# A change to a kernel

A Trainium2 kernel in Tile. Each change is traced through the code before it is run; then its result is given, and at the end why.

## The inputs

From the reference program:

~~~python
D_MODEL = 1024
BATCH = 1
SEQ = 2048
DEPTH = 1
DEC_BATCH = 1
DEC_SEQ = 32
PAST_LEN = 256
CHUNK = 64
BAND_CHUNKS = 8
A_WINDOW = BAND_CHUNKS * CHUNK
N_HEADS_A = 8
HEAD_DIM_A = 64
WIDTH_A = N_HEADS_A * HEAD_DIM_A
REL_CLIP = 256
N_HEADS_B = 4
KEY_DIM_B = 64
VAL_DIM_B = 128
WIDTH_BK = N_HEADS_B * KEY_DIM_B
WIDTH_BV = N_HEADS_B * VAL_DIM_B
GATE_RANK = 16
GATE_TAU = 16.0
GLA_BLOCK = 16
N_MEM = 256
N_HEADS_MEM = 4
HEAD_DIM_MEM = D_MODEL // N_HEADS_MEM
D_FF = -(-(8 * D_MODEL) // (3 * 256)) * 256
MIX_WIDTH = WIDTH_A + WIDTH_BV
IN_SIZES = (WIDTH_A, WIDTH_A, WIDTH_A, WIDTH_BK, WIDTH_BK, WIDTH_BV, GATE_RANK, WIDTH_BV)
IN_OFFSETS = tuple(int(v) for v in np.cumsum(IN_SIZES)[:-1])
IN_WIDTH = sum(IN_SIZES)
EPS = 1e-6
kernel_name = "hybrid_chunkband_gla_stream_step"
_drawn_inputs = setup_inputs
def setup_inputs(seed: int = 0) -> dict:
    key = jax.random.key(seed)
    ks = iter(jax.random.split(key, 40))
    nrm = lambda shape, scale: jax.random.normal(next(ks), shape, jnp.float32) * scale
    gain = lambda shape: 1.0 + nrm(shape, 0.05)
    a_keep = min(A_WINDOW, PAST_LEN)
    L = DEPTH
    return {
        "x_prompt": nrm((BATCH, SEQ, D_MODEL), 1.0),
        "x_sample": nrm((DEC_BATCH, DEC_SEQ, D_MODEL), 1.0),
        "mem_prompt": nrm((BATCH, N_MEM, D_MODEL), 1.0),
        "cache_a_k": nrm((L, DEC_BATCH, a_keep, N_HEADS_A, HEAD_DIM_A), 1.0),
        "cache_a_v": nrm((L, DEC_BATCH, a_keep, N_HEADS_A, HEAD_DIM_A), 1.0),
        "state_gla": nrm((L, DEC_BATCH, N_HEADS_B, KEY_DIM_B, VAL_DIM_B), 1.0),
        "cache_mem_k": nrm((L, DEC_BATCH, N_MEM, N_HEADS_MEM, HEAD_DIM_MEM), 1.0),
        "cache_mem_v": nrm((L, DEC_BATCH, N_MEM, N_HEADS_MEM, HEAD_DIM_MEM), 1.0),
        "g_pre_mix": gain((L, D_MODEL)),
        "w_in": nrm((L, D_MODEL, IN_WIDTH), D_MODEL ** -0.5),
        "rel_bias": nrm((L, N_HEADS_A, 2 * REL_CLIP + 1), 0.2),
        "w_alpha2": nrm((L, GATE_RANK, WIDTH_BK), GATE_RANK ** -0.5),
        "b_alpha": nrm((L, WIDTH_BK), 0.1),
        "g_gla_out": gain((L, WIDTH_BV)),
        "w_o": nrm((L, MIX_WIDTH, D_MODEL), MIX_WIDTH ** -0.5),
        "g_post_mix": gain((L, D_MODEL)),
        "g_pre_mem": gain((L, D_MODEL)),
        "g_mem": gain((L, D_MODEL)),
        "w_mq": nrm((L, D_MODEL, D_MODEL), D_MODEL ** -0.5),
        "w_mk": nrm((L, D_MODEL, D_MODEL), D_MODEL ** -0.5),
        "w_mv": nrm((L, D_MODEL, D_MODEL), D_MODEL ** -0.5),
        "w_mo": nrm((L, D_MODEL, D_MODEL), D_MODEL ** -0.5),
        "g_post_mem": gain((L, D_MODEL)),
        "g_pre_ffn": gain((L, D_MODEL)),
        "w_ffn_gate": nrm((L, D_MODEL, D_FF), D_MODEL ** -0.5),
        "w_ffn_up": nrm((L, D_MODEL, D_FF), D_MODEL ** -0.5),
        "w_ffn_down": nrm((L, D_FF, D_MODEL), D_FF ** -0.5),
        "g_post_ffn": gain((L, D_MODEL)),
    }
def setup_inputs(seed=0):
    import zlib
    import numpy as np
    out = dict(_drawn_inputs(seed))
    spreads = {}
    factors = {}
    for name, (base, spread) in spreads.items():
        noise = np.random.default_rng([zlib.crc32(name.encode()), seed]).standard_normal(out[name].shape)
        drawn = base * np.exp(spread * noise) if base else spread * noise
        out[name] = __import__('jax').numpy.asarray(drawn.astype(out[name].dtype))
    for name, factor in factors.items():
        out[name] = (out[name] * factor).astype(out[name].dtype)
    return out
~~~

## The kernel

This version passes the check below. Parts that the changes do not touch are left out, as marked.

~~~python
from contextlib import ExitStack
from functools import partial
import concourse.bass as bass
import concourse.tile as tile
from concourse import mybir
from concourse._compat import with_exitstack
F32 = mybir.dt.float32
F32R = mybir.dt.float32r
AF = mybir.ActivationFunctionType
ALU = mybir.AluOpType
AX = mybir.AxisListType
PSUM = bass.MemoryType.PSUM
DRAM = bass.MemoryType.DRAM
P = 128
D = 1024
KT = D // P
TP = 2048
TS = 32
T = TP + TS
HA = 8
HB = 4
NMEM = 256
DFF = 2816
NF = DFF // P
EPS = 1e-6
BIG = 1.0e30
def even_split(total, cap):
    n = -(-total // cap)
    base = (total // n) // 2 * 2
    out = [base] * n
    left = total - base * n
    i = 0
    while left > 0:
        out[i] += 2
        left -= 2
        i += 1
    return out
@with_exitstack
def encoder_step(ctx, tc, ins, outs):
    nc = tc.nc
    PE, ACT, DVE, POOL, SP = nc.tensor, nc.scalar, nc.vector, nc.gpsimd, nc.sync
    ACT.preload_act_table_set("natural_log_exp_and_others")
    cpool = ctx.enter_context(tc.tile_pool(name="cpool", bufs=1))
# ... lines 44 to 63 stand in the diff
            flip[0] += 1
            lo_eng = lo_set[0][flip[0] % len(lo_set[0])]
        lo_eng.tensor_tensor(out=lo, in0=src, in1=hi.bitcast(F32), op=ALU.subtract)
    def rstd_of(pool, ps_ap, n, count, name, bufs=2):
        r = pool.tile([P, n], F32, tag="rstd", name=name, bufs=bufs)
        ACT.activation(r, ps_ap, AF.Ln, bias=eps_t, scale=1.0 / count)
        ACT.activation(r, r, AF.Exp, scale=-0.5)
        return r
    def norm_fm(pool, pspool, xs, n, name, tag="dense"):
        acc = pool.tile([P, n], F32, tag="nacc", name=name + "_acc")
        for k in range(KT):
            if k == 0:
                ACT.activation(acc, xs[k], AF.Square)
            else:
                sq = pool.tile([P, n], F32, tag="nsq", name=f"{name}_sq{k}")
                ACT.activation(sq, xs[k], AF.Square)
                (POOL if k % 2 else DVE).tensor_tensor(out=acc, in0=acc, in1=sq, op=ALU.add)
        ps = pspool.tile([P, 512], F32, tag=tag, name=name + "_ps")
        PE.matmul(ps[:, :n], lhsT=ones, rhs=acc, start=True, stop=True)
        return rstd_of(pool, ps[:, :n], n, D, name + "_r")
    def apply_split(pool, xs, g, r, n, dst, name):
        for k in range(KT):
            hf = pool.tile([P, n], F32, tag="hf", name=f"{name}_hf{k}")
            DVE.scalar_tensor_tensor(out=hf, in0=xs[k], scalar=g[:, k : k + 1], in1=r, op0=ALU.mult, op1=ALU.mult)
            hi, lo = dst[k]
            split(hi, lo, hf, POOL)
    def w_piece(wp, src, name, lo_eng=None):
        kk, m = src.shape[1], src.shape[2]
        with tc.high_priority(offset=PRI):
            raw = wp.tile([P, 512], F32, tag="wraw", name=name + "_r")[:, : kk * m].rearrange("p (k m) -> p k m", k=kk)
            SP.dma_start(raw, src)
# ... lines 95 to 99 left out
    def load_w(wp, src, c0, width, name, lo_eng=None):
        kk = 512 // max(width, 128)
        res = []
        for k0 in range(0, KT, kk):
            v = src[k0 * P : (k0 + kk) * P, c0 : c0 + width].rearrange("(k p) m -> p k m", p=P)
# ... lines 105 to 107 left out
    def mm3(ps, parts, first=True, last=True):
# ... lines 109 to 111 left out
        for i, (a, b) in enumerate(seq):
            PE.matmul(ps, lhsT=a, rhs=b, start=first and i == 0, stop=last and i == len(seq) - 1)
    BLK = [(0, 512), (512, 512), (1024, 512), (1536, 544)]
    NB = len(BLK)
    x0d = [dpool.tile([D, n], F32, name=f"x0d{b}") for b, (_, n) in enumerate(BLK)]
    hd = [dpool.tile([D, n], F32, name=f"hd{b}") for b, (_, n) in enumerate(BLK)]
    qad = [[dpool.tile([P, n], F32, name=f"qad{b}_{c}") for c in range(4)] for b, (_, n) in enumerate(BLK)]
    kad = [[dpool.tile([P, 2, n], F32, name=f"kad{b}_{c}") for c in range(4)] for b, (_, n) in enumerate(BLK)]
    vad = [[dpool.tile([n, 256], F32, name=f"vad{b}_{c}") for c in range(2)] for b, (_, n) in enumerate(BLK)]
    qbd = [[dpool.tile([P, n], F32, name=f"qbd{b}_{c}") for c in range(2)] for b, (_, n) in enumerate(BLK)]
    kbd = [[dpool.tile([P, n], F32, name=f"kbd{b}_{c}") for c in range(2)] for b, (_, n) in enumerate(BLK)]
    glow = [dpool.tile([16, n], F32, name=f"glow{b}") for b, (_, n) in enumerate(BLK)]
    vrd = [[dpool.tile([n, 256], F32, name=f"vrd{b}_{c}") for c in range(4)] for b, (_, n) in enumerate(BLK)]
    od = [dpool.tile([D, n], F32, name=f"od{b}") for b, (_, n) in enumerate(BLK)]
    x1d = [dpool.tile([D, n], F32, name=f"x1d{b}") for b, (_, n) in enumerate(BLK)]
    h1d = [dpool.tile([D, n], F32, name=f"h1d{b}") for b, (_, n) in enumerate(BLK)]
    hmd = dpool.tile([D, NMEM], F32, name="hmd")
    mkd = dpool.tile([D, NMEM], F32, name="mkd")
    mvd = dpool.tile([NMEM, D], F32, name="mvd")
    CB = [(i * 416, 416) for i in range(5)]
    h2d = [dpool.tile([D, n], F32, name=f"h2d{b}") for b, (_, n) in enumerate(CB)]
    x2d = [dpool.tile([D, n], F32, name=f"x2d{b}") for b, (_, n) in enumerate(CB)]
    biasd = dpool.tile([HA, 768], F32, name="biasd")
    nbd = dpool.tile([HA, P, 640], F32, name="nbd")
    def pieces(blocks, t0, t1):
        res = []
        for b, (s, n) in enumerate(blocks):
            lo, hi = max(t0, s), min(t1, s + n)
            if lo < hi:
# ... lines 141 to 192 stand in the diff
                raw = sp.tile([P, 544], F32, tag="hr", name=f"{name}_r{k}")[:, :n]
                SP.dma_start(raw, src[k * P : (k + 1) * P, :])
                m_ = mp.tile([P, 2, 544], F32R, tag="mov", name=f"{name}_{k}")
                split(m_[:, 0, :n], m_[:, 1, :n], raw)
                mv.append(m_)
            return mv
        def split_k(ks, kraw):
            for e in range(2):
                own, oth = slice(e * 64, e * 64 + 64), slice(64 - e * 64, 128 - e * 64)
                ACT.copy(ks[own, e], kraw[own])
                DVE.tensor_tensor(out=ks[oth, e], in0=kraw[own], in1=ks[own, e].bitcast(F32), op=ALU.subtract)
        def proj(b, mv):
            s, n = BLK[b]
            chunks = even_split(n, 512)
            tiles = [(i * P, P) for i in range(n // P)] + ([(n // P * P, n % P)] if n % P else [])
            def fm(col, mw, dst, sc, name):
                w = load_w(wp, win, col, mw, name)
                st = sp.tile([P, 544], F32, tag="st", name=name + "_st")
                c0 = 0
                for ci, cn in enumerate(chunks):
                    ps = pd.tile([P, 512], F32, tag="dense", name=f"{name}_ps{ci}")
                    mm3(ps[:mw, :cn], [(w[k], (mv[k][:, 0, c0 : c0 + cn], mv[k][:, 1, c0 : c0 + cn])) for k in range(KT)])
                    if sc is None:
                        DVE.tensor_copy(st[:mw, c0 : c0 + cn], ps[:mw, :cn])
                    else:
                        ACT.mul(st[:mw, c0 : c0 + cn], ps[:mw, :cn], sc)
                    c0 += cn
                if dst is not None:
                    SP.dma_start(dst, st[:mw, :n])
                return st
            def k_out(st, cc):
                for j in range(5):
                    w_ = P if j < 4 else TS
                    pst = pd.tile([P, 512], F32, tag="dense", name=f"kst{cc}_{j}")
                    PE.transpose(pst[:w_, :P], st[:, j * P : j * P + w_], ident)
                    ko = sp.tile([P, 256], F32, tag="stt", name=f"ko{cc}_{j}")[:, :P]
                    DVE.tensor_copy(ko[:w_], pst[:w_, :P])
# ... lines 230 to 233 left out
            def tm(col, dst, name, out_c=None):
                w = load_w(wp, win, col, 256, name)
                for ti, (t, tn) in enumerate(tiles):
                    ps = pd.tile([P, 512], F32, tag="dense", name=f"{name}_ps{ti}")
                    mm3(ps[:tn, :256], [((mv[k][:, 0, t : t + tn], mv[k][:, 1, t : t + tn]), w[k]) for k in range(KT)])
                    st = sp.tile([P, 256], F32, tag="stt", name=f"{name}_st{ti}")
                    (ACT.copy if ti % 2 else DVE.tensor_copy)(st[:tn], ps[:tn, :256])
                    SP.dma_start(dst[t : t + tn], st[:tn])
                    if out_c is not None:
                        if tn == P:
                            SP.dma_start(outs["a_v_p"][0, 0].rearrange("t h d -> t (h d)")[t : t + P, out_c : out_c + 256], st)
                        else:
                            SP.dma_start(outs["a_v_s"][0, 0].rearrange("t h d -> t (h d)")[:, out_c : out_c + 256], st[:TS])
            last = b == NB - 1
            def keys(c):
                st = fm(512 + c * P, P, None, None, f"wka{b}_{c}")
                kst = sp.tile([P, 2, 544], F32R, tag="kst", name=f"ks{b}_{c}", bufs=1)
                split_k(kst[:, :, :n], st[:, :n])
                SP.dma_start(kad[b][c], kst[:, :, :n].bitcast(F32))
                if last:
                    k_out(st, c * P)
            items = []
            for half in range(2):
                for c in (2 * half, 2 * half + 1):
                    items.append(partial(fm, c * P, P, qad[b][c], -0.125, f"wqa{b}_{c}"))
                    items.append(partial(keys, c))
                items.append(partial(tm, 1024 + half * 256, vad[b][half], f"wva{b}_{half}", half * 256 if last else None))
            items.append(partial(fm, 2560, 16, glow[b], None, f"wg{b}"))
            for c in range(2):
                items.append(partial(fm, 1536 + c * P, P, qbd[b][c], 0.125, f"wqb{b}_{c}"))
                items.append(partial(fm, 1792 + c * P, P, kbd[b][c], None, f"wkb{b}_{c}"))
            for c in range(4):
                items.append(partial(tm, (2048, 2304, 2576, 2832)[c], vrd[b][c], f"wvr{b}_{c}"))
            return items
        tall = kp.tile([P, 9, P], F32R, name="tall")
        gmask = kp.tile([P, 7, 64], F32, name="gmask")
        at_p = [kp.tile([P, P], F32, name=f"at{h}") for h in range(HB)]
        for h in range(HB):
# ... lines 272 to 299 stand in the diff
            tall_g = xtile("tall_f1")
            SP.dma_start(tall_g[:, :P], ins["c_tall"][:, 8 * P :])
            DVE.tensor_copy(tall[:, 8], tall_g[:, :P])
            SP.dma_start(gmask.rearrange("p a b -> p (a b)"), ins["c_mask"])
            SP.dma_start(wal[:16], ins["w_alpha2"][0])
            SP.dma_start(wal[16:17], ins["b_alpha"])
            SP.dma_start(ggla, ins["g_gla_out"].broadcast_to([P, 512]))
        def soft_unit(halves, nb_view, nq, ncol, name):
            sb = up.tile([P, 640], F32, tag="sb", name=name + "_sb")
            mn = up.tile([P, 4], F32, tag="mn", name=name + "_mn")
            c0 = 0
            for i, ps in enumerate(halves):
                w = ps.shape[1]
                DVE.tensor_tensor_reduce(out=sb[:nq, c0 : c0 + w], in0=ps, in1=nb_view[:, c0 : c0 + w], scale=1.0, scalar=3.0e38 if i == 0 else mn[:nq, 3:4], op0=ALU.add, op1=ALU.min, accum_out=mn[:nq, 0:1] if i == len(halves) - 1 else mn[:nq, 3:4])
                c0 += w
            sbv = sb[:nq, :ncol]
            ACT.activation(sbv, sbv, AF.Exp, bias=mn[:nq, 0:1], scale=-1.0, accum_out=mn[:nq, 1:2])
            DVE.reciprocal(mn[:nq, 2:3], mn[:nq, 1:2])
            DVE.tensor_scalar(out=sbv, in0=sbv, scalar1=mn[:nq, 2:3], scalar2=None, op0=ALU.mult)
            return sb
        def split_q(qraw, n, name):
            qd = lp.tile([P, 2, 256], F32R, tag="qd", name=name)
            ql = lp.tile([P, 256], F32R, tag="ql", name=name + "_l")
            for e in range(2):
                own, oth = slice(e * 64, e * 64 + 64), slice(64 - e * 64, 128 - e * 64)
                ACT.copy(qd[own, e, :n], qraw[own, :n])
                ACT.copy(qd[oth, e, :n], qraw[own, :n])
                DVE.tensor_tensor(out=ql[own, :n], in0=qraw[own, :n], in1=qd[own, e, :n].bitcast(F32), op=ALU.subtract)
            return qd, ql
        def scores(ps_out, qd, ql, ks, e, q0, nq, k0, ncol):
            own = slice(e * 64, e * 64 + 64)
            PE.matmul(ps_out, lhsT=qd[:, e, q0 : q0 + nq], rhs=ks[:, e, k0 : k0 + ncol], start=True, stop=False)
            PE.matmul(ps_out, lhsT=ql[own, q0 : q0 + nq], rhs=ks[own, e, k0 : k0 + ncol], start=False, stop=True)
        def band_group(t0, c):
            tk0 = max(0, t0 - 4)
            qraw = lp.tile([P, 256], F32, tag="qraw", name=f"q{t0}_{c}")
            for b, lo, hi, off in pieces(BLK, t0 * P, t0 * P + 256):
                SP.dma_start(qraw[:, off : off + hi - lo], qad[b][c][:, lo:hi])
            ks = lp.tile([P, 2, 768], F32R, tag="ks", name=f"ks{t0}_{c}")
            v = lp.tile([P, 6, P], F32, tag="v", name=f"v{t0}_{c}")
            for b, lo, hi, off in pieces(BLK, tk0 * P, (t0 + 2) * P):
                SP.dma_start(ks[:, :, off : off + hi - lo].bitcast(F32), kad[b][c][:, :, lo:hi])
                SP.dma_start(v[:, off // P : (off + hi - lo) // P, :], vad[b][c // 2][lo:hi, (c % 2) * P : (c % 2) * P + P].rearrange("(j p) d -> p j d", p=P))
            nb = lp.tile([P, 2, 640], F32, tag="nb", name=f"nb{t0}_{c}")
            SP.dma_start(nb, nbd[2 * c : 2 * c + 2].rearrange("h p j -> p h j"))
            qd, ql = split_q(qraw, 256, f"qs{t0}_{c}")
            osb = lp.tile([P, 256], F32, tag="osb", name=f"o{t0}_{c}")
            for tt in range(2):
                t = t0 + tt
# ... lines 349 to 354 left out
                for e in range(2):
# ... lines 356 to 360 left out
                        ps = pb.tile([P, 512], F32, tag="band", name=f"s{t}_{h}_{j}")
# ... lines 362 to 364 left out
                    prt = up.tile([P, 5, P], F32, tag="prt", bufs=2, name=f"prt{t}_{h}")
# ... lines 366 to 378 left out
        def band_sample(c):
# ... lines 380 to 385 left out
            kc = up.tile([P, 640], F32, tag="sb", name=f"kc_{c}")[:, :256].rearrange("p (a b) -> p a b", a=2)
            SP.dma_start(kc, ins["cache_a_k"][0, 0].rearrange("(j p) h d -> p j (h d)", p=P)[:, :, c * P : (c + 1) * P])
            pst = pq.tile([P, 4, P], F32, tag="pt", name=f"kcp_{c}")
# ... lines 389 to 395 left out
            nb = lp.tile([P, 2, 640], F32, tag="nb", name=f"snb_{c}")
# ... lines 397 to 400 left out
            for e in range(2):
                h = 2 * c + e
                ps = pb.tile([P, 512], F32, tag="band", name=f"ss_{h}")
# ... lines 404 to 406 left out
                prt = up.tile([P, 5, P], F32, tag="prt", bufs=2, name=f"sprt_{h}")
# ... lines 408 to 437 left out
            zps = pm.tile([P, 512], F32, tag="gla", name=name + "_z")
# ... lines 439 to 454 left out
        def gla_mix(tk, n, st, name, kq, v, laR, sg):
# ... lines 456 to 462 left out
                    eps_ = pm.tile([P, 512], F32, tag="gla", name=f"{name}_e{f}{i0}")
# ... lines 464 to 478 left out
            for f in range(2):
                W = Ws[f]
                for e in range(2):
# ... lines 482 to 485 left out
                    sps = pm.tile([P, 8, 64], F32, tag="gla", name=f"{name}_s{h}")
# ... lines 487 to 497 left out
                    else:
                        for li in range(6):
                            lh, rh = (W[rs, 3 + li, :n], W[rs, 3 + li, :n]) if li < 5 else (kf[:, :n], qf[:, :n])
                            PE.matmul(sps[:n, li, :n], lhsT=lh, rhs=rh, start=True, stop=True)
                        DVE.tensor_tensor(out=ms[:n, 0:6, :n], in0=sps[:n, 0:6, :n], in1=gmask[:n, 1:7, :n], op=ALU.mult)
                        DVE.tensor_reduce(out=at[:n, :n], in_=ms[:n, 0:6, :n].rearrange("p a b -> p b a"), axis=AX.X, op=ALU.add)
            ops_ = pm.tile([P, 4, P], F32, tag="gla", name=f"{name}_o")
            for f in range(2):
                PE.matmul(ops_[:n, 2 * f : 2 * f + 2], lhsT=cqs[f][:, :n], rhs=st[:, f], start=True, stop=False)
                for h in (2 * f, 2 * f + 1):
                    PE.matmul(ops_[:n, h], lhsT=at_p[h][:n, :n], rhs=v[:n, h * P : (h + 1) * P], start=False, stop=h % 2 == 1)
            ob = gp.tile([P, 4, P], F32, tag="ob", name=name + "_ob")
            sm = gp.tile([P, 8], F32, tag="sm", name=name + "_sm")
            for h in range(4):
                ACT.activation(ob[:n, h], ops_[:n, h], AF.Square, accum_out=sm[:n, h : h + 1])
            ACT.activation(sm[:n, 4:8], sm[:n, 0:4], AF.Ln, bias=eps_t[:n], scale=1.0 / P)
            ACT.activation(sm[:n, 4:8], sm[:n, 4:8], AF.Exp, scale=-0.5)
            for h in range(4):
                DVE.scalar_tensor_tensor(out=ob[:n, h], in0=ops_[:n, h], scalar=sm[:n, 4 + h : 5 + h], in1=sg[:n, h * P : (h + 1) * P], op0=ALU.mult, op1=ALU.mult)
            tps = pm.tile([P, 4, P], F32, tag="gla", name=f"{name}_t")
            for f in range(2):
                PE.transpose(tps[:n, f, :], Ws[f][:, i_suf, :n], ident)
            kd = gp.tile([P, 2, P], F32, tag="kd", name=f"{name}_kd")
            ACT.copy(kd[:n], tps[:n, 0:2])
            for f in range(2):
                for e in range(2):
                    h = 2 * f + e
                    rs = slice(e * 64, e * 64 + 64)
                    PE.matmul(tps[rs, 2 + f, :], lhsT=kd[:n, f, rs], rhs=v[:n, h * P : (h + 1) * P], start=True, stop=True)
                for e in range(2):
                    rs = slice(e * 64, e * 64 + 64)
                    DVE.scalar_tensor_tensor(out=st[rs, f, e, :], in0=st[rs, f, e, :], scalar=Ws[f][rs, 0, n - 1 : n], in1=tps[rs, 2 + f, :], op0=ALU.mult, op1=ALU.add)
            tts = pm.tile([P, 4, P], F32, tag="gla", name=name + "_tt")
            for h in range(4):
                PE.transpose(tts[:, h, :n], ob[:n, h], ident[:n, :n])
            obT = gp.tile([P, 4, P], F32, tag="obT", name=name + "_obT")
            DVE.tensor_copy(obT[:, :, :n], tts[:, :, :n])
            SP.dma_start(od[b][512:1024, lo:hi].rearrange("(h p) n -> p h n", p=P), obT[:, :, :n])
        def states_out():
            for e in range(2):
                SP.dma_start(outs["gla_p"][0, 0].rearrange("(f e) d v -> e d f v", f=2)[e], state[e * 64 : e * 64 + 64, :, e, :])
                SP.dma_start(outs["gla_s"][0, 0].rearrange("(f e) d v -> e d f v", f=2)[e], state_s[e * 64 : e * 64 + 64, :, e, :])
        def attn(b):
            t0 = BLK[b][0] // P
            held = {}
            def gates(i):
                held[i] = gla_gates((t0 + i) * P, P, f"g{t0 + i}") if i < 4 else gla_gates(TP, TS, "gs")
            def mix(i):
                if i < 4:
# ... lines 547 to 582 stand in the diff
                for ci, cn in enumerate(chunks):
                    ps = pd.tile([P, 512], F32, tag="dense", name=f"wops{b}_{m}_{ci}")
# ... lines 585 to 607 stand in the diff
                    xr = sp.tile([P, 544], F32, tag="hr", name=f"x0r{b}_{k}")[:, :n]
                    SP.dma_start(xr, x0d[b][k * P : (k + 1) * P, :])
# ... lines 610 to 623 stand in the diff
            def first(tag):
                mv.clear()
                for k2 in range(KT // 2):
                    m_ = mp.tile([P, 2, 544], F32R, tag="mov", name=f"mm{tag}_{k2}")
                    for j in range(2):
                        raw = sp.tile([P, 544], F32, tag="hr", name=f"mm{tag}_r{k2}_{j}")[:, :NMEM]
                        SP.dma_start(raw, hmd[(2 * k2 + j) * P : (2 * k2 + j + 1) * P, :])
                        v = m_[:, :, j * NMEM : (j + 1) * NMEM]
                        split(v[:, 0], v[:, 1], raw)
                        mv.append(v)
            def key(m):
                w = load_w(wp, ins["w_mk"][0], m * P, P, f"wmk{m}")
                ps = pd.tile([P, 512], F32, tag="dense", name=f"mkps{m}")
                mm3(ps[:, :NMEM], [(w[k], (mv[k][:, 0, :NMEM], mv[k][:, 1, :NMEM])) for k in range(KT)])
                kf = sp.tile([P, 544], F32, tag="st", name=f"mkf{m}")
                DVE.tensor_copy(kf[:, :NMEM], ps[:, :NMEM])
                SP.dma_start(mkd[m * P : (m + 1) * P, :], kf[:, :NMEM])
                for j in range(2):
                    pst = pd.tile([P, 512], F32, tag="dense", name=f"mkt{m}_{j}")
                    PE.transpose(pst[:, :P], kf[:, j * P : (j + 1) * P], ident)
                    ko = sp.tile([P, 256], F32, tag="stt", name=f"mko{m}_{j}")[:, :P]
                    ACT.copy(ko, pst[:, :P])
                    SP.dma_start(outs["mem_k"][0, 0].rearrange("t h d -> t (h d)")[j * P : (j + 1) * P, m * P : (m + 1) * P], ko)
            def value(g4):
                w = load_w(wp, ins["w_mv"][0], g4 * 256, 256, f"wmv{g4}")
                for tt in range(2):
                    ps = pd.tile([P, 512], F32, tag="dense", name=f"mvps{g4}_{tt}")
                    mm3(ps[:, :256], [((mv[k][:, 0, tt * P : (tt + 1) * P], mv[k][:, 1, tt * P : (tt + 1) * P]), w[k]) for k in range(KT)])
                    vf = sp.tile([P, 256], F32, tag="stt", name=f"mvf{g4}_{tt}")
                    DVE.tensor_copy(vf, ps[:, :256])
                    SP.dma_start(mvd[tt * P : (tt + 1) * P, g4 * 256 : (g4 + 1) * 256], vf)
# ... lines 655 to 673 stand in the diff
            elif b == NB - 2:
                kv1, kv2 = mem_kv()
                o1, o2, fin = out_proj(0)
                dense = proj(b + 1, mvs[b + 1])
                dense = dense[:-2] + o1 + dense[-2:] + o2 + kv1[:1] + weave(fin, kv1[1:])
            else:
# ... lines 680 to 686 stand in the diff
    with ExitStack() as ph:
        np_ = ph.enter_context(tc.tile_pool(name="bn", bufs=2, **RW))
        mph = ph.enter_context(tc.tile_pool(name="bmh", bufs=10, **RW))
        sp = ph.enter_context(tc.tile_pool(name="bs", bufs=2, **RW))
        kv = ph.enter_context(tc.tile_pool(name="bkv", bufs=1, **RW))
        mp = ph.enter_context(tc.tile_pool(name="bmo", bufs=9, **RW))
        xp = ph.enter_context(tc.tile_pool(name="bx", bufs=16, **RW))
        pd = ph.enter_context(tc.tile_pool(name="bpd", bufs=3, space=PSUM, **RW))
        pt = ph.enter_context(tc.tile_pool(name="bpt", bufs=1, space=PSUM, **RW))
        ps_ = ph.enter_context(tc.tile_pool(name="bps", bufs=2, space=PSUM, **RW))
        pv_ = ph.enter_context(tc.tile_pool(name="bpv", bufs=1, space=PSUM, **RW))
        pn = ph.enter_context(tc.tile_pool(name="bpn", bufs=1, space=PSUM, **RW))
        kTp = kv.tile([P, 2, KT, NMEM], F32R, name="kTp")
        vTp = kv.tile([P, 2, 2, D], F32R, name="vTp")
        def load_kv():
            for q in range(4):
                raw = sp.tile([P, 2, NMEM], F32, tag="kvr", name=f"kr{q}")
                SP.dma_start(raw, mkd[q * 256 : (q + 1) * 256, :].rearrange("(m p) n -> p m n", p=P))
                split(kTp[:, 0, 2 * q : 2 * q + 2], kTp[:, 1, 2 * q : 2 * q + 2], raw)
            for q in range(4):
                raw = sp.tile([P, 2, NMEM], F32, tag="kvr", name=f"vr{q}")
                SP.dma_start(raw, mvd[:, q * 256 : (q + 1) * 256].rearrange("(t p) n -> p t n", p=P))
                split(vTp[:, 0, :, q * 256 : (q + 1) * 256], vTp[:, 1, :, q * 256 : (q + 1) * 256], raw)
        def mem_h(b):
            s, n = CB[b]
            mv = []
            for k in range(KT):
                raw = np_.tile([P, 416], F32, tag="hr", name=f"h1_{b}_{k}", bufs=3)
                for bb, lo, hi, off in pieces(BLK, s, s + n):
# ... lines 716 to 718 left out
                mv.append(m_)
            return mv
        def mem_attn(b, mv):
# ... lines 722 to 728 left out
            def queries(h):
                q2 = []
                qfs = []
                for j in range(2):
                    m = 2 * h + j
                    w = load_w(wp, ins["w_mq"][0], m * P, P, f"wmq{b}_{m}")
                    ps = pd.tile([P, 512], F32, tag="dense", name=f"mqps{b}_{m}")
# ... lines 736 to 743 left out
            def head(h, q2, qfs):
                if npr < n:
# ... lines 746 to 749 left out
                    pst = pt.tile([P, 2, NMEM], F32, tag="tr", name=f"kst{h}")
# ... lines 751 to 756 left out
                for qi, (q0, nq, who) in enumerate(qt):
# ... lines 758 to 763 left out
                    st = sp.tile([P, 4], F32, tag="st4", name=f"mst{b}_{h}_{qi}", bufs=4)
# ... lines 765 to 769 left out
                    pp = pt.tile([P, 4, P], F32, tag="tr", name=f"mpt{b}_{h}_{qi}")
# ... lines 771 to 798 left out
                ps = pd.tile([P, 512], F32, tag="dense", name=f"mops{b}_{m}")
# ... lines 800 to 808 left out
                DVE.scalar_tensor_tensor(out=y[k], in0=y[k], scalar=gains["g_post_mem"][:, k : k + 1], in1=r, op0=ALU.mult, op1=ALU.mult)
# ... lines 810 to 813 left out
                DVE.scalar_tensor_tensor(out=y[k], in0=y[k], scalar=gains["g_pre_ffn"][:, k : k + 1], in1=r, op0=ALU.mult, op1=ALU.mult)
                SP.dma_start(h2d[b][k * P : (k + 1) * P, :], y[k])
        mv = mem_h(0)
        load_kv()
        for b in range(len(CB)):
            mo = mem_attn(b, mv)
            if b + 1 < len(CB):
                mv = mem_h(b + 1)
            mem_out(b, mo)
    CF = [(0, (348, 348)), (696, (346, 346)), (1388, (346, 346))]
    with ExitStack() as ph:
        xp = ph.enter_context(tc.tile_pool(name="cx", bufs=4, **RW))
        mp2 = ph.enter_context(tc.tile_pool(name="cmX", bufs=8, **RW))
        sp = ph.enter_context(tc.tile_pool(name="cs", bufs=2, **RW))
        mp1 = ph.enter_context(tc.tile_pool(name="cm2", bufs=8, **RW))
        tp = ph.enter_context(tc.tile_pool(name="ct", bufs=2, **RW))
        pd = ph.enter_context(tc.tile_pool(name="cpd", bufs=5, space=PSUM, **RW))
        pt = ph.enter_context(tc.tile_pool(name="cpt", bufs=2, space=PSUM, **RW))
        pn = ph.enter_context(tc.tile_pool(name="cpn", bufs=1, space=PSUM, **RW))
        def ffn_h(b):
            s, chunks = CF[b]
            n = sum(chunks)
            mv = []
# ... lines 837 to 844 left out
        mv = ffn_h(0)
        for b, (s, chunks) in enumerate(CF):
            offs = [(0, chunks[0]), (chunks[0], chunks[1])]
            acc = [xp.tile([P, KT, 348], F32, tag="acc", name=f"acc{b}_{ci}") for ci in range(2)]
# ... lines 849 to 857 left out
                        pg = pd.tile([P, 512], F32, tag="dense", name=f"pg{b}_{f}_{ci}")
                        mm3(pg[:, :n], [(wg[k], rhs[k]) for k in range(KT)])
                        pu = pd.tile([P, 512], F32, tag="dense", name=f"pu{b}_{f}_{ci}")
# ... lines 861 to 876 left out
                        ps = pd.tile([P, 512], F32, tag="dense", name=f"pdn{b}_{g}_{m}_{ci}")
# ... lines 878 to 884 left out
            if b + 1 < len(CF):
                mv = mv_next
            for ci, (c0, n) in enumerate(offs):
# ... lines 888 to 893 left out
                    DVE.scalar_tensor_tensor(out=a[:, k, :n], in0=a[:, k, :n], scalar=gains["g_post_ffn"][:, k : k + 1], in1=r, op0=ALU.mult, op1=ALU.mult)
                    POOL.tensor_tensor(out=a[:, k, :n], in0=a[:, k, :n], in1=xr[:, :n], op=ALU.add)
                t = 0
                while t < n:
                    tn = min(P, n - t)
                    g0 = s + c0 + t
                    if g0 < TP:
                        tn = min(tn, TP - g0)
                    yo = tp.tile([P, D], F32, tag="yo", name=f"yo{b}_{ci}_{t}")
                    for hh in range(2):
                        pst = pt.tile([P, 4, P], F32, tag="tr", name=f"yt{b}_{ci}_{t}_{hh}")
# ... lines 905 to 937 left out
def kernel(**inputs):
# ... lines 939 to 944 left out
    arrays, ins, outs = {}, {}, {}
# ... lines 946 to 948 left out
    for name, a in host.items():
        arrays[f"in_{name}_dram"] = a
        ins[name] = nc.dram_tensor(f"in_{name}_dram", a.shape, _mybir.dt.from_np(a.dtype), kind="ExternalInput").ap()
    for i, (name, shape) in enumerate(_OUTS):
        outs[name] = nc.dram_tensor(f"out_{i}_dram", shape, F32, kind="ExternalOutput").ap()
# ... lines 954 to 957 left out
~~~

## The check

Each version is built for the chip and then run in the instruction-level simulator with its race detector on. The run must end, and the outputs must be finite and agree with the reference within bounds. A version can fail by a data race, a semaphore race, a deadlock, NaN or inf, wrong values, a read of memory that it has not written, or a refusal by the build. The simulator fills memory that was never written with NaN and refuses most reads of bytes that still belong to an earlier tile. Tile gives a tile its slot at its first write; tiles of one tag take their slots in the order in which the code first writes them, while other ready work may be reordered; a deadlock over slots is found when the kernel is built.

## Change 1, to the kernel above

~~~diff
--- before.py
+++ after.py
@@ -44,20 +44,21 @@
     wp = ctx.enter_context(tc.tile_pool(name="wpool", bufs=4))
     dpool = ctx.enter_context(tc.tile_pool(name="dpool", bufs=1, space=DRAM))
     RW = dict(reuse_waits="tile")
+    PRI = 4000
     ident = cpool.tile([P, P], F32, name="ident")
-    SP.dma_start(ident, ins["c_ident"])
+    with tc.high_priority(offset=2 * PRI):
+        SP.dma_start(ident, ins["c_ident"])
     ones = cpool.tile([P, P], F32, name="ones")
     DVE.memset(ones, 1.0)
     eps_t = cpool.tile([P, 1], F32, name="eps_t")
     DVE.memset(eps_t, EPS)
     gains = {}
-    for gname in ("g_pre_mix", "g_post_mix", "g_pre_mem", "g_mem", "g_post_mem", "g_pre_ffn", "g_post_ffn"):
+    def load_gain(gname):
         gt = cpool.tile([P, KT], F32, name=gname)
         SP.dma_start(gt, ins[gname][0].rearrange("(k p) -> p k", p=P))
         gains[gname] = gt
     flip = [0]
     lo_set = [[nc.gpsimd, nc.vector, nc.gpsimd]]
-    PRI = 4000
     def split(hi, lo, src, lo_eng=None):
         ACT.copy(hi, src)
         if lo_eng is None:
@@ -141,52 +142,64 @@
                 res.append((b, lo - s, hi - s, lo - t0))
         return res
     win = ins["w_in"][0]
+    def norm_tile(alloc, pspool, tag, rpool, src, tn, g, x_dst, h_dst, name, urgent=False):
+        xt = alloc(name + "_xt")
+        with tc.high_priority(offset=2 * PRI if urgent else 0):
+            SP.dma_start(xt[:tn], src)
+        xT = alloc(name + "_xT")[:, : KT * tn].rearrange("p (k n) -> p k n", k=KT)
+        for hh in range(2):
+            pst = pspool.tile([P, 4, P], F32, tag=tag, name=f"{name}_ps{hh}")
+            for j in range(4):
+                PE.transpose(pst[:, j, :tn], xt[:tn, (hh * 4 + j) * P : (hh * 4 + j + 1) * P], ident[:tn, :tn])
+            (ACT.copy if hh else DVE.tensor_copy)(xT[:, hh * 4 : hh * 4 + 4], pst[:, :, :tn])
+        if x_dst is not None:
+            SP.dma_start(x_dst.rearrange("(k p) n -> p k n", p=P), xT)
+        sq = xt[:, : KT * tn].rearrange("p (k n) -> p k n", k=KT)
+        ACT.activation(sq, xT, AF.Square)
+        DVE.tensor_tensor(out=sq[:, 0:4], in0=sq[:, 0:4], in1=sq[:, 4:8], op=ALU.add)
+        DVE.tensor_tensor(out=sq[:, 0:2], in0=sq[:, 0:2], in1=sq[:, 2:4], op=ALU.add)
+        DVE.tensor_tensor(out=sq[:, 0], in0=sq[:, 0], in1=sq[:, 1], op=ALU.add)
+        ps = pspool.tile([P, 512], F32, tag=tag, name=name + "_n")
+        PE.matmul(ps[:, :tn], lhsT=ones, rhs=sq[:, 0], start=True, stop=True)
+        r = rstd_of(rpool, ps[:, :tn], tn, D, name + "_r", 1)
+        for k in range(KT):
+            DVE.scalar_tensor_tensor(out=xT[:, k], in0=xT[:, k], scalar=g[:, k : k + 1], in1=r, op0=ALU.mult, op1=ALU.mult)
+        SP.dma_start(h_dst.rearrange("(k p) n -> p k n", p=P), xT)
     with ExitStack() as ph:
-        kp = ph.enter_context(tc.tile_pool(name="ac", bufs=1))
-        lp = ph.enter_context(tc.tile_pool(name="al", bufs=2))
-        up = ph.enter_context(tc.tile_pool(name="au", bufs=3))
-        gp = ph.enter_context(tc.tile_pool(name="ag", bufs=1))
-        mp = ph.enter_context(tc.tile_pool(name="am", bufs=10))
-        sp = ph.enter_context(tc.tile_pool(name="as", bufs=2))
-        xp = ph.enter_context(tc.tile_pool(name="ax", bufs=5))
-        pb = ph.enter_context(tc.tile_pool(name="apb", bufs=2, space=PSUM))
-        pq = ph.enter_context(tc.tile_pool(name="apq", bufs=1, space=PSUM))
-        po_ = ph.enter_context(tc.tile_pool(name="apo", bufs=1, space=PSUM))
-        pd = ph.enter_context(tc.tile_pool(name="apd", bufs=2, space=PSUM))
-        pm = ph.enter_context(tc.tile_pool(name="apm", bufs=2, space=PSUM))
+        ip = ph.enter_context(tc.tile_pool(name="ix", bufs=8))
+        ir = ph.enter_context(tc.tile_pool(name="ir", bufs=2))
+        ips = ph.enter_context(tc.tile_pool(name="ips", bufs=6, space=PSUM))
+        load_gain("g_pre_mix")
+        for t in range(BLK[0][1] // P):
+            norm_tile(lambda n: ip.tile([P, D], F32, tag="xi", name=n), ips, "tr", ir, ins["x_prompt"][0, t * P : (t + 1) * P, :], P, gains["g_pre_mix"], x0d[0][:, t * P : (t + 1) * P], hd[0][:, t * P : (t + 1) * P], f"h0_{t}", True)
+    with ExitStack() as ph:
+        lp = ph.enter_context(tc.tile_pool(name="al", bufs=2, **RW))
+        kp = ph.enter_context(tc.tile_pool(name="ac", bufs=1, **RW))
+        up = ph.enter_context(tc.tile_pool(name="au", bufs=3, **RW))
+        gp = ph.enter_context(tc.tile_pool(name="ag", bufs=1, **RW))
+        mp = ph.enter_context(tc.tile_pool(name="am", bufs=10, **RW))
+        sp = ph.enter_context(tc.tile_pool(name="as", bufs=2, **RW))
+        xp = ph.enter_context(tc.tile_pool(name="ax", bufs=5, **RW))
+        pb = ph.enter_context(tc.tile_pool(name="apb", bufs=2, space=PSUM, **RW))
+        pq = ph.enter_context(tc.tile_pool(name="apq", bufs=1, space=PSUM, **RW))
+        po_ = ph.enter_context(tc.tile_pool(name="apo", bufs=1, space=PSUM, **RW))
+        pd = ph.enter_context(tc.tile_pool(name="apd", bufs=2, space=PSUM, **RW))
+        pm = ph.enter_context(tc.tile_pool(name="apm", bufs=2, space=PSUM, **RW))
         def xtile(name):
             return xp.tile([P, 1088], F32, tag="xw", name=name)
-        def norm_tile(src, tn, g, x_dst, h_dst, name):
-            xt = xtile(name + "_xt")[:, :D]
-            SP.dma_start(xt[:tn], src)
-            xT = xtile(name + "_xT")[:, : KT * tn].rearrange("p (k n) -> p k n", k=KT)
-            for hh in range(2):
-                pst = pm.tile([P, 4, P], F32, tag="gla", name=f"{name}_ps{hh}")
-                for j in range(4):
-                    PE.transpose(pst[:, j, :tn], xt[:tn, (hh * 4 + j) * P : (hh * 4 + j + 1) * P], ident[:tn, :tn])
-                (ACT.copy if hh else DVE.tensor_copy)(xT[:, hh * 4 : hh * 4 + 4], pst[:, :, :tn])
-            if x_dst is not None:
-                SP.dma_start(x_dst.rearrange("(k p) n -> p k n", p=P), xT)
-            sq = xt[:, : KT * tn].rearrange("p (k n) -> p k n", k=KT)
-            ACT.activation(sq, xT, AF.Square)
-            DVE.tensor_tensor(out=sq[:, 0:4], in0=sq[:, 0:4], in1=sq[:, 4:8], op=ALU.add)
-            DVE.tensor_tensor(out=sq[:, 0:2], in0=sq[:, 0:2], in1=sq[:, 2:4], op=ALU.add)
-            DVE.tensor_tensor(out=sq[:, 0], in0=sq[:, 0], in1=sq[:, 1], op=ALU.add)
-            ps = pm.tile([P, 512], F32, tag="gla", name=name + "_n")
-            PE.matmul(ps[:, :tn], lhsT=ones, rhs=sq[:, 0], start=True, stop=True)
-            r = rstd_of(sp, ps[:, :tn], tn, D, name + "_r", 1)
-            for k in range(KT):
-                DVE.scalar_tensor_tensor(out=xT[:, k], in0=xT[:, k], scalar=g[:, k : k + 1], in1=r, op0=ALU.mult, op1=ALU.mult)
-            SP.dma_start(h_dst.rearrange("(k p) n -> p k n", p=P), xT)
+        def a_tile(name):
+            return xtile(name)[:, :D]
         def make_h(b):
             s, n = BLK[b]
+            items = []
             t = 0
             while t < n:
                 g0 = s + t
                 tn = P if g0 < TP else TS
                 src = ins["x_prompt"][0, g0 : g0 + tn, :] if g0 < TP else ins["x_sample"][0]
-                norm_tile(src, tn, gains["g_pre_mix"], x0d[b][:, t : t + tn], hd[b][:, t : t + tn], f"h{b}_{t}")
+                items.append(partial(norm_tile, a_tile, pm, "gla", sp, src, tn, gains["g_pre_mix"], x0d[b][:, t : t + tn], hd[b][:, t : t + tn], f"h{b}_{t}"))
                 t += tn
+            return items
         def load_mov(src, n, name):
             mv = []
             for k in range(KT):
@@ -272,28 +285,29 @@
             POOL.memset(at_p[h][64:128, 0:64], 0.0)
         wal = kp.tile([32, 256], F32, name="wal")
         ggla = kp.tile([P, 512], F32, name="ggla")
-        def mixer_consts():
+        anti = up.tile([P, P], F32, tag="prt", bufs=2, name="anti")
+        def bias_rows():
             rb = xtile("rb")[:HA, :768]
             SP.dma_start(rb[:, 383:767], ins["rel_rev"][:, 0:384])
             SP.dma_start(rb[:, 0:1], ins["rel_rev"][:, 0:1])
             DVE.tensor_copy(rb[:, 1:383], rb[:, 0:1].broadcast_to([HA, 382]))
             DVE.memset(rb[:, 767:768], 0.0)
             SP.dma_start(biasd, rb)
-            anti = up.tile([P, P], F32, tag="prt", bufs=2, name="anti")
             SP.dma_start(anti, ins["c_anti"])
-            for h in range(HA):
-                fl = xtile(f"fl{h}")
-                src = biasd[h : h + 1, 0:640]
-                src = bass.AP(tensor=src.tensor, offset=src.offset, ap=[[1, P], [1, 640]])
-                SP.dma_start(fl[:, :640], src)
-                nb = up.tile([P, 640], F32, tag="sb", name=f"nb{h}")
-                for j in range(2):
-                    ps = pb.tile([P, 512], F32, tag="band", name=f"flp{h}_{j}")
-                    PE.matmul(ps[:, :320], lhsT=anti, rhs=fl[:, j * 320 : j * 320 + 320], start=True, stop=True)
-                    ACT.mul(nb[:, j * 320 : j * 320 + 320], ps[:, :320], -1.0)
-                DVE.memset(nb[0:64, 576:640], BIG)
-                DVE.memset(nb[64:128, 0:64], BIG)
-                SP.dma_start(nbd[h], nb)
+        def bias_head(h):
+            fl = up.tile([P, 640], F32, tag="sb", name=f"fl{h}")
+            src = biasd[h : h + 1, 0:640]
+            src = bass.AP(tensor=src.tensor, offset=src.offset, ap=[[1, P], [1, 640]])
+            SP.dma_start(fl, src)
+            nb = up.tile([P, 640], F32, tag="sb", name=f"nb{h}")
+            for j in range(2):
+                ps = pb.tile([P, 512], F32, tag="band", name=f"flp{h}_{j}")
+                PE.matmul(ps[:, :320], lhsT=anti, rhs=fl[:, j * 320 : j * 320 + 320], start=True, stop=True)
+                ACT.mul(nb[:, j * 320 : j * 320 + 320], ps[:, :320], -1.0)
+            DVE.memset(nb[0:64, 576:640], BIG)
+            DVE.memset(nb[64:128, 0:64], BIG)
+            SP.dma_start(nbd[h], nb)
+        def gla_consts():
             tall_f = xtile("tall_f0")
             SP.dma_start(tall_f[:, : 8 * P], ins["c_tall"][:, : 8 * P])
             DVE.tensor_copy(tall[:, 0:8], tall_f[:, : 8 * P].rearrange("p (a b) -> p a b", a=8))
@@ -547,36 +561,50 @@
                     gla_mix((t0 + i) * P, P, state, f"g{t0 + i}", *held.pop(i))
                 else:
                     gla_mix(TP, TS, state_s, "gs", *held.pop(i))
-            ng = 5 if b == NB - 1 else 4
-            items = [partial(gates, 0)]
-            for i in range(8):
-                items.append(partial(band_group, t0 + 2 * (i // 4), i % 4))
-                if i % 2 == 1:
-                    if i // 2 + 1 < ng:
-                        items.append(partial(gates, i // 2 + 1))
-                    items.append(partial(mix, i // 2))
+            order = (0, 4, 1, 2, 3) if b == NB - 1 else (0, 1, 2, 3)
+            bands = [partial(band_group, t0 + 2 * (i // 4), i % 4) for i in range(8)]
             if b == NB - 1:
-                for c in range(2):
-                    items.append(partial(band_sample, c))
-                items.append(partial(mix, 4))
-                for c in range(2, 4):
-                    items.append(partial(band_sample, c))
+                for c in range(4):
+                    bands.insert(2 + 3 * c if c < 3 else 9, partial(band_sample, c))
+            items = [partial(gates, order[0])]
+            for i, o in enumerate(order):
+                items += bands[i * len(bands) // len(order) : (i + 1) * len(bands) // len(order)]
+                if i + 1 < len(order):
+                    items.append(partial(gates, order[i + 1]))
+                items.append(partial(mix, o))
+            if b == NB - 1:
                 items.append(states_out)
             return items
-        def weave(*lists):
-            todo = [((i + 0.5) / len(items), li, i, it) for li, items in enumerate(lists) for i, it in enumerate(items)]
+        def weave(*lists, lead=1.0):
+            todo = [((i + 0.5) / len(items) * (1.0 if li else lead), li, i, it) for li, items in enumerate(lists) for i, it in enumerate(items)]
             return [it for *_, it in sorted(todo, key=lambda x: x[:3])]
-        def merge(*lists):
-            for it in weave(*lists):
+        def merge(*lists, lead=1.0):
+            for it in weave(*lists, lead=lead):
                 it()
         def out_proj(b):
             s, n = BLK[b]
             chunks = even_split(n, 512)
-            mv, y, ys = [], [], []
+            mv, y, ys, accs = [], [], [], []
             def first():
                 mv.extend(load_mov(od[b], n, f"om{b}"))
                 y.extend(xtile(f"y1_{b}_{j}")[:, : 2 * n].rearrange("p (k n) -> p k n", k=2) for j in range(4))
                 ys.extend(y[k // 2][:, k % 2] for k in range(KT))
+                accs.append(xtile(f"acc1_{b}")[:, : 2 * n].rearrange("p (k n) -> p k n", k=2))
+            def square(k, name):
+                if k == 0:
+                    ACT.activation(accs[0][:, 0], ys[0], AF.Square)
+                else:
+                    sq = sp.tile([P, 544], F32, tag="st", name=f"{name}_{b}_{k}")[:, :n]
+                    ACT.activation(sq, ys[k], AF.Square)
+                    DVE.tensor_tensor(out=accs[0][:, 0], in0=accs[0][:, 0], in1=sq, op=ALU.add)
+            def rstd(name):
+                acc, c0 = accs[0], 0
+                for ci, cn in enumerate(chunks):
+                    ps = pm.tile([P, 512], F32, tag="gla", name=f"{name}_{b}_ps{ci}")
+                    PE.matmul(ps[:, :cn], lhsT=ones, rhs=acc[:, 0, c0 : c0 + cn], start=True, stop=True)
+                    ACT.activation(acc[:, 1, c0 : c0 + cn], ps[:, :cn], AF.Ln, bias=eps_t, scale=1.0 / D)
+                    c0 += cn
+                ACT.activation(acc[:, 1], acc[:, 1], AF.Exp, scale=-0.5)
             def tile_m(m):
                 w = load_w(wp, ins["w_o"][0], m * P, P, f"wo{b}_{m}")
                 c0 = 0
@@ -585,23 +613,7 @@
                     mm3(ps[:, :cn], [(w[k], (mv[k][:, 0, c0 : c0 + cn], mv[k][:, 1, c0 : c0 + cn])) for k in range(KT)])
                     (ACT.copy if m % 2 else DVE.tensor_copy)(ys[m][:, c0 : c0 + cn], ps[:, :cn])
                     c0 += cn
-            def ssq(acc, name):
-                ACT.activation(acc[:, 0], ys[0], AF.Square)
-                for k in range(1, KT):
-                    sq = sp.tile([P, 544], F32, tag="st", name=f"{name}{k}")[:, :n]
-                    ACT.activation(sq, ys[k], AF.Square)
-                    DVE.tensor_tensor(out=acc[:, 0], in0=acc[:, 0], in1=sq, op=ALU.add)
-                c0 = 0
-                for ci, cn in enumerate(chunks):
-                    ps = pm.tile([P, 512], F32, tag="gla", name=f"{name}ps{ci}")
-                    PE.matmul(ps[:, :cn], lhsT=ones, rhs=acc[:, 0, c0 : c0 + cn], start=True, stop=True)
-                    ACT.activation(acc[:, 1, c0 : c0 + cn], ps[:, :cn], AF.Ln, bias=eps_t, scale=1.0 / D)
-                    c0 += cn
-                ACT.activation(acc[:, 1], acc[:, 1], AF.Exp, scale=-0.5)
-            accs = []
-            def norm1():
-                accs.append(xtile(f"acc1_{b}")[:, : 2 * n].rearrange("p (k n) -> p k n", k=2))
-                ssq(accs[0], f"sqa_{b}_")
+                square(m, "sqa")
             def resid(j):
                 acc = accs[0]
                 for k in (2 * j, 2 * j + 1):
@@ -610,14 +622,13 @@
                     DVE.scalar_tensor_tensor(out=ys[k], in0=ys[k], scalar=gains["g_post_mix"][:, k : k + 1], in1=acc[:, 1], op0=ALU.mult, op1=ALU.mult)
                     POOL.tensor_tensor(out=ys[k], in0=ys[k], in1=xr, op=ALU.add)
                     SP.dma_start(x1d[b][k * P : (k + 1) * P, :], ys[k])
-            def norm2():
-                ssq(accs[0], f"sqb_{b}_")
+                    square(k, "sqb")
             def scale(j):
                 acc = accs[0]
                 for k in (2 * j, 2 * j + 1):
                     DVE.scalar_tensor_tensor(out=ys[k], in0=ys[k], scalar=gains["g_pre_mem"][:, k : k + 1], in1=acc[:, 1], op0=ALU.mult, op1=ALU.mult)
                     SP.dma_start(h1d[b][k * P : (k + 1) * P, :], ys[k])
-            fin = [norm1] + [partial(resid, j) for j in range(4)] + [norm2] + [partial(scale, j) for j in range(4)]
+            fin = [partial(rstd, "sqa")] + [partial(resid, j) for j in range(4)] + [partial(rstd, "sqb")] + [partial(scale, j) for j in range(4)]
             return [first], [partial(tile_m, m) for m in range(KT)], fin
         def mem_kv():
             mv = []
@@ -655,19 +666,19 @@
                     SP.dma_start(outs["mem_v"][0, 0].rearrange("t h d -> t (h d)")[tt * P : (tt + 1) * P, g4 * 256 : (g4 + 1) * 256], vf)
             return [partial(first, 0)] + [partial(key, m) for m in range(KT)], [partial(first, 1)] + [partial(value, g) for g in range(4)]
         mvs = {}
+        LEAD = (0.5, 0.5, 0.5, 0.5)
         def prefetch(b):
             mvs[b] = load_mov(hd[b], BLK[b][1], f"mv{b}")
-        make_h(0)
         prefetch(0)
-        make_h(1)
-        mixer_consts()
-        merge(proj(0, mvs[0]) + [partial(prefetch, 1)])
+        consts = [bias_rows] + [partial(bias_head, h) for h in range(HA)] + [gla_consts]
+        consts += [partial(load_gain, g) for g in ("g_post_mix", "g_pre_mem", "g_mem", "g_post_mem", "g_pre_ffn", "g_post_ffn")]
+        merge(proj(0, mvs[0]) + [partial(prefetch, 1)], consts + make_h(1))
         for b in range(NB):
             if b + 2 < NB:
-                make_h(b + 2)
+                merge(make_h(b + 2))
             if b == NB - 2:
                 for tt in range(2):
-                    norm_tile(ins["mem_prompt"][0, tt * P : (tt + 1) * P, :], P, gains["g_mem"], None, hmd[:, tt * P : (tt + 1) * P], f"hm{tt}")
+                    norm_tile(a_tile, pm, "gla", sp, ins["mem_prompt"][0, tt * P : (tt + 1) * P, :], P, gains["g_mem"], None, hmd[:, tt * P : (tt + 1) * P], f"hm{tt}")
             pre = [partial(prefetch, b + 2)] if b + 2 < NB else []
             if b < NB - 2:
                 dense = proj(b + 1, mvs[b + 1]) + pre
@@ -680,7 +691,7 @@
                 p1, p2, pfin = out_proj(1)
                 o1, o2, fin = out_proj(2)
                 dense = p1 + p2 + kv2[:1] + weave(pfin, kv2[1:]) + o1 + o2 + fin
-            merge(attn(b), dense)
+            merge(attn(b), dense, lead=LEAD[b])
         o1, o2, fin = out_proj(NB - 1)
         merge(o1 + o2 + fin)
     lo_set[0] = [POOL, DVE]
~~~

### Trace

1. The hunks in order.
- Hunk 1: `PRI` moves up, and the `ident` load gets high priority. The gain loop becomes `load_gain`, called later.
- Hunk 2: `norm_tile` takes its allocator, PSUM pool and tag as arguments. A new phase has pools `ix` (8 x [P,1024]), `ir` and `ips` (6 PSUM slots, tag "tr") for block 0. The phase A pools get `**RW`. `make_h` returns items.
- Hunk 3: `anti` (tag "prt", bufs=2) is declared outside. `mixer_consts` splits into `bias_rows`, `bias_head` and `gla_consts`. `fl` moves from "xw" to "sb" (bufs=3).
- Hunk 4: the order of gates, mix and band items changes, and `weave` gains `lead`. `acc1` ("xw", bufs=5) is allocated in `first`. `square` and `rstd` are new.
- Hunks 5 and 6: `ssq`, `norm1` and `norm2` go, and `square` is called in `tile_m` and `resid`.
- Hunks 7 and 8: consts and `make_h(1)` are merged with `proj(0)`; `lead=0.5`.

2. New phase. Four tiles t=0..3 take two "xi" tiles each, 8 in 8 slots. PSUM tiles [P,4,P] and [P,512] fp32 are 2 KiB each, so 6 slots are 6 banks, closed before phase A opens its 2+1+1+2+2 = 8. `load_gain("g_pre_mix")` precedes the first `gains["g_pre_mix"]`. The writes cover `x0d[0]` and `hd[0]` columns 0..511, which `prefetch(0)` reads afterwards. SBUF here is about 32 KiB plus the constants and `wp`.

3. Gain lookups. Is any key read before it is loaded? `make_h(1)` evaluates `gains["g_pre_mix"]` when building its partials, and it exists. `gains["g_mem"]` is read at b=2, after the merge. `g_post_mix` and `g_pre_mem` are read inside `resid` and `scale`, later still. The other three belong to later phases. Every key is present in time.

4. First merge. The first list has `proj(0)` = 2x5+1+4+4 = 19 items plus `prefetch(1)`, 20 in all; the last sits at 19.5/20 = 0.975. The second list has 1+8+1+6 = 16 consts plus 4 norm tiles, also 20, with the last norm tile at 0.975. The sort key is `(position, li, i)`, so on the tie li=0 comes first. The traced order ends: `h1_256` (0.925, li=1), `prefetch(1)` (0.975, li=0), `h1_384` (0.975, li=1).

5. What does `prefetch(1)` read? `load_mov(hd[1], 512, ...)` runs `SP.dma_start(raw, src[k * P : (k + 1) * P, :])`, all 512 columns of `hd[1]` for k=0..7. Columns 384..511 are written only by `SP.dma_start(h_dst.rearrange(...), xT)` in `h1_384`, with `h_dst = hd[1][:, 384:512]`. That write is traced after the read. Tile derives dependencies from the traced access history, so the pair is a write after read: the loads come first, and the store waits on them. In the old code `make_h(1)` ran fully before the merge. No other line writes those columns, so the eight loads read DRAM bytes of `hd[1]` that were never written, on every schedule.

6. Check on the count, since the tie decides it. `make_h(1)`: `BLK[1] = (512, 512)`, g0 = 512..896 < 2048, tn = 128, four items. `proj(0)`: each half gives (fm, keys) x 2 plus one tm = 5, so 10; `wg` makes 11; 2 x 2 makes 15; four `wvr` make 19. Both positions are computed as `19.5 / 20 * 1.0` with the default lead 1.0, and are bitwise equal. The finding of step 5 stands. If the load itself is let through, NaN fills `mv1` columns 384..511 and flows through `proj(1)` into q, k and v for tokens 896..1023.

7. `bias_head`. `fl` and `nb` share "sb", two live of three slots. `fl{h}` is freed after its two matmuls, `nb{h}` after `SP.dma_start(nbd[h], nb)`. `fl{h+1}` takes the third slot, and `nb{h+1}` waits for `fl{h}`, whose readers depend on nothing later. `anti` is first written in `bias_rows`, item 0, before the heads. The read pattern reaches offset 127+639 = 766 < 768 of `biasd`, which `bias_rows` writes whole. `gla_consts` precedes `attn(0)`.

8. `attn` order. For b<3: 8 bands, 2 per step, as before. For b=3: inserts at 2, 5, 8, 9 give 12 bands, sliced at 0, 2, 4, 7, 9, 12, which covers all. `gates(4)` runs before `mix(0)`, `mix(4)` uses `state_s`, and the prompt order 0,1,2,3 on `state` is kept. At most two gate sets are held, as before. The slot counts inside `gla_gates` are in lines left out.

9. `lead=0.5` only pulls attention earlier against `dense`. `attn(b)` reads `qad`, `kad` and `vad` of blocks up to b, written by earlier merges. `out_proj(0)` at b=2 and `out_proj(1)`, `out_proj(2)` at b=3 read finished `od` blocks. The "mov" tag sequence inside `dense` is unchanged.

10. "xw" slots in `out_proj`: four y tiles plus `acc1` fill all 5. First writes are y0 (m=0), acc (`square(0)`), y1, y2, y3. At b=3, `pfin` completes before `o1` in the list, so block 2's tiles wait only on earlier-traced readers. The `hm` norm tiles are traced before the b=2 merge. No cycle appears in the printed lines.

11. `square` in `resid`. `square(0, "sqb")` overwrites `acc[:, 0]`, last read by the matmuls of `rstd("sqa")`. `resid` reads `acc[:, 1]`, which is rewritten only by `rstd("sqb")` after j=3. `ys[k]` is squared after the POOL add. The values equal those of `ssq`. 2 x 544 = 1088 fits the tile. All operands are SBUF or PSUM on ACT and DVE, which is legal.

12. Weighing. The one certain fault is step 5: `prefetch(1)` is traced before the last norm tile of block 1, and it loads columns 384..511 of `hd[1]` before any write. It occurs at the end of the first merge, ahead of all attention work. A slot deadlock from the new ordering or from `**RW` is not shown by the printed lines. The forecast is a failure by a read of unwritten memory, with NaN downstream as the form it would take if the read is not flagged.

Verdict before the run: it reads memory that it has not written, or goes out of bounds (chance of passing: 4 in 100).

### Result

The version produced NaN or inf.

~~~text
NonfiniteError: hd1_75 has 16384 nan elements, 25%
~~~

## Trying a fix

Step 5 found this fault. `hd1_75` is likely `hd[1]` with a build suffix; 16384 elements are 128 x 128, and 25% is 128 of the 512 columns that one slice holds, matching columns 384..511. A repair has to trace `prefetch(1)` after all of `make_h(1)`.

~~~diff
--- before.py
+++ after.py
@@ -673,5 +673,6 @@
         consts = [bias_rows] + [partial(bias_head, h) for h in range(HA)] + [gla_consts]
         consts += [partial(load_gain, g) for g in ("g_post_mix", "g_pre_mem", "g_mem", "g_post_mem", "g_pre_ffn", "g_post_ffn")]
-        merge(proj(0, mvs[0]) + [partial(prefetch, 1)], consts + make_h(1))
+        merge(proj(0, mvs[0]), consts + make_h(1))
+        prefetch(1)
         for b in range(NB):
             if b + 2 < NB:
~~~

With `prefetch(1)` behind the merge, every store into `hd[1]` is traced before the eight loads, so Tile makes the loads wait. `proj(0)` keeps 19 items and still precedes the loads, which leaves the "mov" order intact; only the weave positions shift slightly. Later prefetches already follow `merge(make_h(b + 2))`. The remaining risk is a fault behind this one, in the new attention order, the `**RW` pools or left-out lines. A pass is more likely than not. Chance of passing: 83 in 100.

The patched version passed the check.

The run confirms that tracing `prefetch(1)` after the merge removes the NaN, and that no fault behind it fails the check; the patched version was not run on a chip. The patch cures the fault. It gives up only the place of `prefetch(1)` inside the weave: loads of `hd[1]` are now traced behind every item of the merge. The later merges show no second place to mend.

## Why change 1 failed

The deciding rule is in the code: `weave` sorts by `x[:3]`, that is position, then list index, so list 0 wins a tie. Tile takes its dependencies from the order in which accesses are traced, so a read traced ahead of the write gets no wait on it. Before the change, the call `make_h(1)` completed ahead of the merge, which protected the same loads.

On a chip. The loads would fetch stale DRAM bytes, and `proj(1)` would compute from them for tokens 896..1023 (not run).

The trace in hindsight. Steps 4 to 6 decided it: the tie, the read ahead of its write, and the count of both lists. Step 12 ranked the form of the report wrongly, and the verdict repeats it: the run reported NaN, not a flagged read of unwritten memory. The NaN was reported in the DRAM tensor itself, not downstream in q, k and v. Step 8 left the `gla_gates` slots open on left-out lines, and steps 10 and 12 left a slot deadlock unproven. The patched version keeps the attention order and `**RW`, and it builds and passes. The trace named no second fault.

To carry over. When a producer that used to run whole is turned into items interleaved by a sort, check for each consumer's read that every write of the bytes it needs sorts before it, ties and tie-break included. Tile follows trace order, so a read traced first gets what the bytes held before the write.
